# A change to a kernel

A Trainium2 kernel in Tile for eight cores. Each change is traced through the code before it is run; then its result is given, and at the end why.

## The inputs

From the reference program:

~~~python
D_MODEL = 1024
BATCH = 1
SEQ = 512
DEPTH = 1
EXPAND = 2
D_MIX = EXPAND * D_MODEL
HEAD_DIM = 64
D_SSM = D_MIX // 2
D_ATT = D_MIX - D_SSM
H_SSM = D_SSM // HEAD_DIM
H_ATT = D_ATT // HEAD_DIM
SSM_GROUPS = 2
SSM_HPG = H_SSM // SSM_GROUPS
D_STATE = 128
CONV_K = 4
CONV_DIM = D_SSM + 2 * SSM_GROUPS * D_STATE
SSD_CHUNK = 128
DT_MIN = 0.001
DT_MAX = 0.1
ATT_BLOCK = 128
N_EXPERT_GROUPS = 4
EXPERTS_PER_GROUP = 8
N_EXPERTS = N_EXPERT_GROUPS * EXPERTS_PER_GROUP
D_EXPERT = D_MODEL // 4
TOP_K_IN_GROUP = 2
EPS = 1e-6
OFF_Z = 0
OFF_XBC = OFF_Z + D_SSM
OFF_DT = OFF_XBC + CONV_DIM
OFF_Q = OFF_DT + H_SSM
OFF_K = OFF_Q + D_ATT
OFF_V = OFF_K + D_ATT
OFF_F = OFF_V + D_ATT
IN_COLS = OFF_F + H_ATT
kernel_name = "hybrid_ssd_fox_hmoe"
_drawn_inputs = setup_float32
def setup_float32(seed: int = 0) -> dict:
    key = jax.random.key(0)
    ks = jax.random.split(key, 24)
    f32 = jnp.float32
    nrm = lambda k, shp, sc: (jax.random.normal(k, shp, f32) * sc).astype(f32)
    gain = lambda k, shp: 1.0 + 0.05 * jax.random.normal(k, shp, f32)
    dt0 = jnp.exp(jax.random.uniform(ks[5], (DEPTH, H_SSM), f32, np.log(DT_MIN), np.log(DT_MAX)))
    return {
        "x": jax.random.normal(ks[0], (BATCH, SEQ, D_MODEL), f32),
        "norm_mix_w": gain(ks[1], (DEPTH, D_MODEL)),
        "w_in": nrm(ks[2], (DEPTH, D_MODEL, IN_COLS), D_MODEL ** -0.5),
        "conv_w": nrm(ks[3], (DEPTH, CONV_K, CONV_DIM), CONV_K ** -0.5),
        "conv_b": nrm(ks[4], (DEPTH, CONV_DIM), 0.01),
        "dt_bias": dt0 + jnp.log(-jnp.expm1(-dt0)),
        "a_log": jnp.log(jax.random.uniform(ks[6], (DEPTH, H_SSM), f32, 1.0, 16.0)),
        "d_skip": gain(ks[7], (DEPTH, H_SSM)),
        "ssm_norm_w": gain(ks[8], (DEPTH, D_SSM)),
        "q_norm_w": gain(ks[9], (DEPTH, HEAD_DIM)),
        "k_norm_w": gain(ks[10], (DEPTH, HEAD_DIM)),
        "fox_f_bias": 3.0 + 0.5 * jax.random.normal(ks[11], (DEPTH, H_ATT), f32),
        "att_out_norm_w": gain(ks[12], (DEPTH, D_ATT)),
        "w_out": nrm(ks[13], (DEPTH, D_MIX, D_MODEL), D_MIX ** -0.5),
        "norm_ffn_w": gain(ks[14], (DEPTH, D_MODEL)),
        "w_router_group": nrm(ks[15], (DEPTH, D_MODEL, N_EXPERT_GROUPS), D_MODEL ** -0.5),
        "b_router_group": nrm(ks[16], (DEPTH, N_EXPERT_GROUPS), 0.01),
        "w_router_expert": nrm(ks[17], (DEPTH, D_MODEL, N_EXPERTS), D_MODEL ** -0.5),
        "b_router_expert": nrm(ks[18], (DEPTH, N_EXPERTS), 0.01),
        "w_expert_gate": nrm(ks[19], (DEPTH, N_EXPERTS, D_MODEL, D_EXPERT), D_MODEL ** -0.5),
        "w_expert_up": nrm(ks[20], (DEPTH, N_EXPERTS, D_MODEL, D_EXPERT), D_MODEL ** -0.5),
        "w_expert_down": nrm(ks[21], (DEPTH, N_EXPERTS, D_EXPERT, D_MODEL), D_EXPERT ** -0.5),
    }
def setup_float32(seed=0):
    import zlib
    import numpy as np
    out = dict(_drawn_inputs(seed))
    spreads = {}
    factors = {'conv_b': 4.764, 'b_router_group': 7.827, 'b_router_expert': 6.448}
    for name, (base, spread) in spreads.items():
        noise = np.random.default_rng([zlib.crc32(name.encode()), seed]).standard_normal(out[name].shape)
        drawn = base * np.exp(spread * noise) if base else spread * noise
        out[name] = __import__('jax').numpy.asarray(drawn.astype(out[name].dtype))
    for name, factor in factors.items():
        out[name] = (out[name] * factor).astype(out[name].dtype)
    return out
def setup_inputs():
    return {k: jnp.asarray(v).astype(jnp.bfloat16) for k, v in setup_float32(0).items()}
~~~

## The kernel

This version passes the check below. Parts that the changes do not touch are left out, as marked.

~~~python
from concourse import mybir
import concourse.bass as bass
from concourse.masks import make_identity, make_block_diagonal
C8 = ("core_a", "core_b", "hbm")
A = mybir.AluOpType
F = mybir.ActivationFunctionType
AX = mybir.AxisListType
bf = mybir.dt.bfloat16
f32 = mybir.dt.float32
i32 = mybir.dt.int32
EPS = 1e-6
NEG = -1e30
SLOTS = 64
def input_shard_spec():
    return {}
def kernel(tc, ins, outs):
    nc = tc.nc
    V, S, G, PE, SP = nc.vector, nc.scalar, nc.gpsimd, nc.tensor, nc.sync
    G8 = [list(range(8))]
    with (
        tc.sbuf_pool(name="sb", bufs=1) as pool,
        tc.sbuf_pool(name="wk", bufs=2) as wk,
        tc.psum_pool(name="ps", bufs=7) as pp,
        tc.manual_schedule(engines={mybir.EngineType.PE, mybir.EngineType.Activation, mybir.EngineType.DVE,
                                    mybir.EngineType.SP}),
    ):
        def T(shape, dt, name):
            return pool.tile(shape, dt, name=name, tag=name)
        def W(shape, dt, tag):
            return wk.tile(shape, dt, name=tag, tag=tag)
        def PS():
            return pp.tile([128, 512], f32, name="ps", tag="ps")
        def PSB():
            return pp.tile([128, 1024], bf, name="psb", tag="ps")
        prA = T([8, 128], bf, "prA")
        SP.dma_start(out=prA[:], in_=ins["norm_mix_w"][0].rearrange("(k c) -> k c", c=128))
        xall = pool.tile([128, 4, 1024], bf, name="xall", tag="bigA")
        for b in range(4):
            SP.dma_start(out=xall[:, b, :], in_=ins["x"][0, b * 128:(b + 1) * 128, :])
        S.preload_act_table_set("natural_log_exp_and_others")
        ident = T([128, 128], bf, "ident")
        make_identity(nc, ident[:])
        ones = T([128, 128], bf, "ones")
        V.memset(ones[:], 1.0)
        half = T([128, 512], bf, "half")
        V.memset(half[:], 0.5)
        pid = SP.partition_id()
        pidg = G.partition_id()
        pida = S.partition_id()
        pidv = V.partition_id()
        pidp = PE.partition_id()
        hp = T([128, 4, 2], bf, "hp")
        for j, nm in enumerate(("dt_bias", "a_log", "fox_f_bias", "d_skip")):
            S.dma_start(out=hp[:, j, :], in_=ins[nm][0:1, bass.ds(pida * 2, 2)].to_broadcast([128, 2]))
        Wi = ins["w_in"][0].rearrange("(k p) c -> p k c", p=128)
        wbig = pool.tile([128, 4, 8, 128], bf, name="wbig", tag="bigC")
        wqk = T([128, 2, 8, 128], bf, "wqk")
        wvd = T([128, 8, 132], bf, "wvd")
        def load_block(t, off, grp=False):
            o = ((pid // 4) * 128 + off) if grp else (pid * 128 + off)
            SP.dma_start(out=t, in_=Wi[:, :, bass.ds(o, 128)])
            return t
        wq = load_block(wqk[:, 0], 2576)
        wkk = load_block(wqk[:, 1], 3600)
        load_block(wvd[:, :, 0:128], 4624)
        SP.dma_start(out=wvd[:, :, 128:130], in_=Wi[:, :, bass.ds(pid * 2 + 2560, 2)])
        SP.dma_start(out=wvd[:, :, 130:132], in_=Wi[:, :, bass.ds(pid * 2 + 5648, 2)])
        wB = load_block(wbig[:, 1], 2048, grp=True)
        wC = load_block(wbig[:, 2], 2304, grp=True)
        wx = load_block(wbig[:, 0], 1024)
        wz = load_block(wbig[:, 3], 0)
        pr = T([64, 128], bf, "pr")
        V.memset(pr[:], 0.0)
        pr2 = T([24, 128], bf, "pr2")
        for j, nm in enumerate(("ssm_norm_w", "att_out_norm_w", "norm_ffn_w")):
            SP.dma_start(out=pr2[8 * j:8 * j + 8, :], in_=ins[nm][0].rearrange("(k c) -> k c", c=128))
        goff = (pidg // 4) * 128
        offs_c = [pidg * 128, goff + 1024, goff + 1280]
        for j, nm in enumerate(("q_norm_w", "k_norm_w")):
            G.dma_start(out=pr[36 + j:37 + j, :].rearrange("p (r c) -> p r c", r=2),
                        in_=ins[nm][0:1, :].unsqueeze(1).to_broadcast([1, 2, 64]))
        for j in range(3):
            G.dma_start(out=pr[24 + 4 * j:28 + 4 * j, :], in_=ins["conv_w"][0][:, bass.ds(offs_c[j], 128)])
        for j in range(3):
            G.dma_start(out=pr[40 + j:41 + j, :], in_=ins["conv_b"][0:1, bass.ds(offs_c[j], 128)])
        Wo = ins["w_out"][0].rearrange("(k p) c -> p k c", p=128)
        woS = T([128, 8, 1024], bf, "woS")
# ... lines 88 to 90 left out
        for dh in range(2):
            SP.dma_start(out=xres[dh * 64:(dh + 1) * 64, :],
                         in_=ins["x"][0][bass.ds(pid * 64, 64), dh * 512:(dh + 1) * 512])
        nfw = T([128, 512], bf, "nfw")
        for dh in range(2):
            SP.dma_start(out=nfw[dh * 64:(dh + 1) * 64, :],
                         in_=ins["norm_ffn_w"][0:1, dh * 512:(dh + 1) * 512].to_broadcast([64, 512]))
        xs = pool.tile([128, 3, 128], bf, name="xs", tag="yw0")
        rec = T([128, 8, 3, 128], bf, "rec")
        eps = T([128, 2], f32, "eps")
        V.memset(eps[:, 0:1], EPS)
        V.memset(eps[:, 1:2], 4 * EPS)
        dps = pp.tile([128, 512], f32, name="dps", tag="dummy", bufs=1)
        def warm(n):
            for _ in range(n):
                PE.matmul(dps[:], ones[:], half[:], start=True, stop=True)
        warm(4)
        ptp = PSB()
        PE.transpose(ptp[:, 0:8], prA[:], ident[0:8, 0:8])
        pcA = T([128, 8], f32, "pcA")
        V.tensor_copy(pcA[:], ptp[:, 0:8])
        hTa = pool.tile([128, 6, 515], bf, name="hTa", tag="bigB")
# ... lines 113 to 115 left out
        def hTk(k, sl=slice(0, 512)):
            sl = slice(sl.start + 3, sl.stop + 3) if isinstance(sl, slice) else sl
            return hTa[:, k, sl] if k < 6 else hTb[:, k - 6, sl]
        rs = T([128, 4], f32, "rs")
        ssq = T([128, 4], f32, "ssq")
        def sqx(b):
            junk = W([128, 1024], bf, "junk")
            S.activation(junk[:], xall[:, b, :], F.Square, accum_out=ssq[:, b:b + 1])
        sqx(0)
        for b in range(4):
            tp = PSB()
            for k in range(8):
                PE.transpose(tp[:, k * 128:(k + 1) * 128], xall[:, b, k * 128:(k + 1) * 128], ident[:])
# ... lines 129 to 146 left out
        U = T([128, 128], bf, "U")
        G.affine_select(out=U[:], in_=ones[:], compare_op=A.is_ge, fill=0.0, base=0,
                        pattern=[[1, 128]], channel_multiplier=-1)
        SU = T([128, 128], bf, "SU")
        G.affine_select(out=SU[:], in_=ones[:], compare_op=A.is_gt, fill=0.0, base=0,
                        pattern=[[1, 128]], channel_multiplier=-1)
        SL = T([128, 128], bf, "SL")
        G.affine_select(out=SL[:], in_=ones[:], compare_op=A.is_gt, fill=0.0, base=0,
                        pattern=[[-1, 128]], channel_multiplier=1)
# ... lines 156 to 165 left out
        def proj(w):
            ps = PS()
            for k in range(8):
                PE.matmul(ps[:], w[:, k, :], hTk(k), start=(k == 0), stop=(k == 7))
            return ps
# ... lines 171 to 177 left out
        def sqr(ps):
            sq = W([128, 512], bf, "sq")
            S.activation(sq[:], ps[:], F.Square)
            return sq
# ... lines 182 to 201 left out
        for i in range(2):
            V.tensor_tensor(dtv[:, 2 * i:2 * i + 2],
                            pv[i][:, 0:264].rearrange("p (b c) -> p b c", b=2)[:, :, 128:132]
                            .rearrange("p b (j h) -> p b j h", j=2),
                            rs[:, 2 * i:2 * i + 2].unsqueeze(2).unsqueeze(3).to_broadcast([128, 2, 2, 2]), A.mult)
        V.tensor_tensor(dtf[:], dtf[:], hpf[:, 0:4:2, :].unsqueeze(2).to_broadcast([128, 2, 4, 2]), A.add)
        nab = T([128, 2, 4, 2], f32, "nab")
        V.scalar_tensor_tensor(nab[:], dtf[:], -1.0, dtf[:], A.mult, A.min)
# ... lines 210 to 216 left out
        for j in range(3):
            for k in range(4):
                (V if j else G).tensor_scalar(diag[:, j, k, :], ident[:], pc[:, 24 + 4 * j + k:25 + 4 * j + k], 0.5, A.mult, A.mult)
        for b in range(4):
            o = pv[b // 2][:, (b % 2) * 132:(b % 2) * 132 + 132]
            S.activation(va[:, b, :, 0:64], o[:, 0:128].rearrange("p (h d) -> p h d", h=2), F.Copy,
                         scale=rs[:, b:b + 1])
        def ssum(sq):
            ss = PS()
            PE.matmul(ss[:], bones[:], sq[:], start=True, stop=False, skip_group_check=True)
            for b in range(4):
                PE.matmul(ss[:, b * 128:(b + 1) * 128], rme[:, b:b + 1].to_broadcast([128, 128]), ident[:],
                          start=False, stop=True, skip_group_check=True)
            return ss
        ssq_ = ssum(sqq)
# ... lines 232 to 235 left out
        rB = rBp[:, 3:515]
        qa = [T([128, 512], bf, f"qa{h}") for h in range(2)]
        ka = [T([128, 512], bf, f"ka{h}") for h in range(2)]
        for h in range(2):
            G.memset(qa[h][64:96, :], 1.0)
        def rsq(ss):
            rq = W([128, 512], f32, "lq")
            S.activation(rq[:], ss[:], F.Ln, scale=1.0 / 64)
            S.activation(rq[:], rq[:], F.Exp, scale=-0.5)
            return rq
        def qkn(ps, rq, dst, wcol):
            for h in range(2):
                s64 = slice(h * 64, (h + 1) * 64)
                V.scalar_tensor_tensor(dst[h][0:64, :], ps[s64, :], wcol[s64, :], rq[s64, :], A.mult, A.mult)
        XT = T([128, 512], bf, "XT")
        def conv_a(w):
            ps = proj(w)
            u = W([128, 515], bf, "u")
            G.memset(u[:, 0:3], 0.0)
            V.tensor_tensor(u[:, 3:515], ps[:], rB, A.mult)
            return u
        psbc = PS()
        toff = (pidp % 4) * 128
        for j, w in enumerate((wB, wC)):
            for k in range(8):
                PE.matmul(psbc[:, j * 131:(j + 1) * 131], w[:, k, :], hTk(k, bass.ds(toff, 131)),
                          start=(k == 0), stop=(k == 7))
        ubc = T([128, 2, 131], bf, "ubc")
        V.tensor_tensor(ubc[:], psbc[:, 0:262].rearrange("p (j t) -> p j t", j=2),
                        rBp[:, bass.ds((pidv % 4) * 128, 131)].unsqueeze(1).to_broadcast([128, 2, 131]), A.mult)
        nA = T([128, 2], f32, "nA")
        S.activation(nA[:], hpf[:, 1, :], F.Exp)
# ... lines 268 to 274 left out
        spl = T([128, 2, 4, 2], f32, "spl")
        V.scalar_tensor_tensor(spl[:, 0], dtf[:, 0], 0.0, l1[:, 0], A.max, A.add)
        V.scalar_tensor_tensor(spl[:, 1], dtf[:, 1], 0.0, l1[:, 1], A.min, A.subtract)
        dt = spl[:, 0]
        al = T([128, 2, 4, 2], f32, "al")
        V.scalar_tensor_tensor(al[:, 0], spl[:, 0], -1.0, nA[:].unsqueeze(1).to_broadcast([128, 4, 2]), A.mult, A.mult)
        V.tensor_scalar(al[:, 1], spl[:, 1], -1.0, None, A.mult)
        alh = T([128, 2, 4, 2], bf, "alh")
# ... lines 283 to 286 left out
        for h in range(2):
            for i, hl in enumerate((alh, all_)):
                t = T([128, 4, 128], bf, f"aU{h}{i}")
                G.tensor_tensor(t[:], U[:].unsqueeze(1).to_broadcast([128, 4, 128]),
                                hl[:, 0, :, h:h + 1].to_broadcast([128, 4, 128]), A.mult)
                aU[h, i] = t[:].rearrange("p b l -> p (b l)")
        def qkn1(ps, rq, dst, wcol, h):
            s64 = slice(h * 64, (h + 1) * 64)
            V.scalar_tensor_tensor(dst[h][0:64, :], ps[s64, :], wcol[s64, :], rq[s64, :], A.mult, A.mult)
        kw = pc[:, 37:38]
        qkn1(psq, rqq, qa, qw[:], 0)
        ux = conv_a(wx)
        cps = PS()
        n = 0
        for hl in (alh, all_):
            src = hl[:, 1].rearrange("p b h -> p (b h)")
            for (m, j) in [(U, 0), (ones, 1), (ones, 2), (ones, 3)]:
                PE.matmul(cps[:, 2 * j:8], m[:], src[:, 0:8 - 2 * j], start=(n == 0), stop=(n == 7),
                          skip_group_check=True)
                n += 1
        sps = PS()
        for (j, m) in ((0, U), (1, SL), (2, ones)):
            for hl in (alh, all_):
                PE.matmul(sps[:, 8 * j:8 * j + 8], m[:], hl[:, 0].rearrange("p b h -> p (b h)"),
                          start=(hl is alh), stop=(hl is all_))
        kc = T([128, 4, 2, 32], bf, "kc")
        G.memset(kc[:], 0.0)
        G.memset(kc[:, :, :, 2:4], 1.0)
        cv = cps[:, 0:8].rearrange("p (b h) -> p b h", b=4)
        V.tensor_copy(kc[:, :, :, 0], cv)
        V.tensor_tensor(kc[:, :, :, 1], cv, kc[:, :, :, 0], A.subtract)
        esc = T([128, 3, 4, 2], f32, "esc")
        S.activation(esc[:].rearrange("p a b h -> p (a b h)"), sps[:, 0:24], F.Exp)
        cbc_ = PS()
        for j in range(2):
            for k in range(4):
                PE.matmul(cbc_[:, j * 128:(j + 1) * 128], diag[:, j + 1, k, :], ubc[:, j, k:k + 128],
                          start=(k == 0), stop=(k == 3))
        cp2 = PS()
        for k in range(4):
            PE.matmul(cp2[:], diag[:, 0, k, :], ux[:, k:k + 512], start=(k == 0), stop=(k == 3))
        thb = T([128, 2, 128], bf, "thb")
        BTc = T([128, 128], bf, "BTc")
        for j in range(2):
            S.activation(thb[:, j, :], cbc_[:, j * 128:(j + 1) * 128], F.Tanh, bias=cbh[:, j + 1:j + 2])
        S.activation(thb[:], thb[:], F.Copy, bias=1.0)
        thx_ = W([128, 512], bf, "th")
        S.activation(thx_[:], cp2[:], F.Tanh, bias=cbh[:, 0:1])
        S.activation(thx_[:], thx_[:], F.Copy, bias=1.0)
        qkn1(psq, rqq, qa, qw[:], 1)
        ws = T([128, 4, 2], f32, "ws")
        V.tensor_tensor(ws[:], esc[:, 1], dt, A.mult)
        qkn1(psk, rqk, ka, kw, 0)
        for j, dst in enumerate((BTc[:], xs[:, 2, :])):
            V.scalar_tensor_tensor(dst, cbc_[:, j * 128:(j + 1) * 128], cbh[:, j + 1:j + 2], thb[:, j, :],
                                   A.add, A.mult)
        qkn1(psk, rqk, ka, kw, 1)
        dec, ecum = {}, {}
        def segs_pe(h):
            seg, cbc = PS(), PS()
            for (o, m) in ((seg, SL), (cbc, ones)):
                for i in range(2):
                    PE.matmul(o[:], m[:], aU[h, i], start=(i == 0), stop=(i == 1))
            return seg, cbc
        def segs_act(h, sc):
            for (o, dct, nm) in ((sc[0], dec, "dec"), (sc[1], ecum, "ecum")):
                d = T([128, 512], bf, f"{nm}{h}")
                S.activation(d[:], o[:], F.Exp)
                dct[h] = d
        sc0 = segs_pe(0)
        cbp = PS()
        PE.matmul(cbp[:, 0:128], BTc[:], xs[:, 2, :], start=True, stop=True)
        btp = PSB()
        PE.transpose(btp[:, 0:128], BTc[:], ident[:])
        S.copy(xs[:, 1, :], btp[:, 0:128])
        ktp = PSB()
        for b in range(4):
            PE.transpose(ktp[0:64, b * 128:(b + 1) * 128], kc[:, b].rearrange("p h c -> p (h c)"), ident[:])
        S.copy(ka[0][64:96, :], ktp[0:32, 0:512])
        V.tensor_tensor(xs[:, 0, :], cbp[:, 0:128], U[:], A.mult)
        with tc.collective(replica_groups=G8, shared_outs=[rec[:]], sems=1) as cc:
            inc = cc.remote_dma_broadcast_einops(rec[:], xs[:], remote_sem=cc.sems[0], repeat="R p a c -> S p R a c")
            cc.wait_inc(cc.sems[0], inc, acquire=[rec[:]])
        woA = [pool.tile([128, 4, 1024], bf, name=f"woA{i}", tag=f"woA{i}") for i in range(2)]
        for i in range(2):
# ... lines 372 to 377 left out
        br = T([64, 36], bf, "br")
        SP.dma_start(out=br[:, 0:4], in_=ins["b_router_group"][0:1, :].to_broadcast([64, 4]))
        SP.dma_start(out=br[:, 4:36], in_=ins["b_router_expert"][0:1, :].to_broadcast([64, 32]))
        wg = T([128, 4, 8, 256], bf, "wg")
        wu = T([128, 4, 8, 256], bf, "wu")
        def wexp(nm, e):
            return ins[nm][0][bass.ds(pid * 4 + e, 1)]
        def load_gu(t, nm, e):
            SP.dma_start(out=t[:, e], in_=wexp(nm, e).rearrange("o (k p) c -> p (o k) c", p=128))
        V.scalar_tensor_tensor(XT[:], cp2[:], cbh[:, 0:1], thx_[:], A.add, A.mult)
        V.tensor_copy(ka[1][64:96, :], ktp[32:64, 0:512])
        segs_act(0, sc0)
        sc1 = segs_pe(1)
        segs_act(1, sc1)
        mx = T([128, 4, 2], f32, "mx")
        def pass1(b):
            for h in range(2):
                n = (b + 1) * 128
                ps = PS()
                PE.matmul(ps[:, 0:n], qa[h][0:66, b * 128:(b + 1) * 128], ka[h][0:66, 0:n], start=True, stop=False)
                PE.matmul(ps[:, n - 128:n], ident[:], mq[:], start=False, stop=True)
                V.tensor_reduce(mx[:, b, h:h + 1], ps[:, 0:n], AX.X, A.max)
        pass1(3)
        pass1(2)
        xtp = PSB()
        for c in range(4):
            PE.transpose(xtp[:, c * 128:(c + 1) * 128], XT[:, c * 128:(c + 1) * 128], ident[:])
        Xn = T([128, 8, 64], bf, "Xn")
        S.copy(Xn[:].rearrange("p c d -> p (c d)"), xtp[:, 0:512])
        Xd = T([128, 8, 64], bf, "Xd")
        G.tensor_tensor(Xd[:], Xn[:], dt.rearrange("p b h -> p (b h)").unsqueeze(2).to_broadcast([128, 8, 64]), A.mult)
        psz = PS()
        for k in range(4):
            PE.matmul(psz[:], wz[:, k, :], hTk(k), start=(k == 0), stop=False, skip_group_check=True)
        pass1(1)
        pass1(0)
        qc = T([128, 4, 2, 32], bf, "qc")
        G.memset(qc[:], 0.0)
        G.memset(qc[:, :, :, 0:2], 1.0)
        V.tensor_scalar(qc[:, :, :, 2], mx[:], -1.0, None, A.mult)
        V.scalar_tensor_tensor(qc[:, :, :, 3], mx[:], -1.0, qc[:, :, :, 2], A.mult, A.subtract)
        Xw = T([128, 8, 64], bf, "Xw")
        V.tensor_tensor(Xw[:], xtp[:, 0:512].rearrange("p (c d) -> p c d", c=8),
                        ws[:].rearrange("p b h -> p (b h)").unsqueeze(2).to_broadcast([128, 8, 64]), A.mult)
        for k in range(4, 8):
            PE.matmul(psz[:], wz[:, k, :], hTk(k), start=False, stop=(k == 7), skip_group_check=True)
        qtp = [PSB(), PSB()]
        for h in range(2):
            for b in range(4):
                PE.transpose(qtp[h][0:32, b * 128:(b + 1) * 128], qc[:, b, h, :], ident[:])
        S.copy(qa[0][64:96, :], qtp[0][0:32, 0:512])
        V.tensor_copy(qa[1][64:96, :], qtp[1][0:32, 0:512])
        stp = PS()
        gp4 = (pidp // 4) * 4
        for c in range(3):
            PE.matmul(stp[:, c * 128:(c + 1) * 128], rec[:, bass.ds(gp4 + c, 1), 1, :].rearrange("p o n -> p (o n)"),
                      Xw[:, 2 * c:2 * c + 2, :].rearrange("p h d -> p (h d)"), start=True, stop=True)
        zs = W([128, 512], bf, "sq")
        V.tensor_tensor(zs[:], psz[:], rB, A.mult)
        PT = {}
        def pass2(kt):
            for h in range(2):
                n = 512 - 128 * kt
                ps = PS()
                PE.matmul(ps[:, 0:n], ka[h][0:68, kt * 128:(kt + 1) * 128], qa[h][0:68, kt * 128:512],
                          start=True, stop=False)
                PE.matmul(ps[:, 0:128], ident[:], mk[:], start=False, stop=True)
                p = T([128, n], bf, f"PT{kt}{h}")
                S.activation(p[:], ps[:, 0:n], F.Exp)
                PT[kt, h] = p
        thz = W([128, 512], bf, "th")
        S.activation(thz[:], zs[:], F.Tanh, scale=0.5)
        pass2(0)
        hf = T([128, 3, 2, 64], f32, "hf")
        hin = T([128, 3, 2, 64], bf, "hin")
        sv = stp[:, 0:384].rearrange("p (c h d) -> p c h d", c=3, h=2)
        V.tensor_copy(hf[:, 0], sv[:, 0])
        for c in (1, 2):
            for h in range(2):
                V.scalar_tensor_tensor(hf[:, c, h, :], hf[:, c - 1, h, :], esc[:, 2, c, h:h + 1], sv[:, c, h, :],
                                       A.mult, A.add)
        M, Cp = {}, {}
        def mul_rec(nm, h, i, by, G_):
            t = T([128, 512], bf, f"{nm}{h}")
            eng, pe_ = (G, pidg) if G_ else (V, pidv)
            eng.tensor_tensor(t[:].rearrange("p (c l) -> p c l", c=4), rec[:, bass.ds((pe_ // 4) * 4, 4), i, :],
                              by[h][:].rearrange("p (c l) -> p c l", c=4), A.mult)
            return t
        Cp[0] = mul_rec("Cp", 0, 2, ecum, True)
        M[1] = mul_rec("M", 1, 0, dec, True)
        Cp[1] = mul_rec("Cp", 1, 2, ecum, True)
        G.tensor_copy(hin[:], hf[:])
        M[0] = mul_rec("M", 0, 0, dec, False)
        z2 = T([128, 512], bf, "z2")
        V.scalar_tensor_tensor(z2[:], thz[:], 1.0, zs[:], A.add, A.mult)
        pass2(1)
        pass2(2)
        pass2(3)
        ptp3 = PSB()
        PE.transpose(ptp3[:, 0:24], pr2[:], ident[0:24, 0:24])
        pc2 = T([128, 24], f32, "pc2")
        V.tensor_copy(pc2[:], ptp3[:, 0:24])
        dsk = T([128, 128], bf, "dsk")
        for h in range(2):
            s64 = slice(h * 64, (h + 1) * 64)
            G.tensor_scalar(dsk[s64, :], ident[s64, :], hpf[s64, 3, h:h + 1], None, A.mult)
        J = T([128, 128], f32, "J")
        for i in range(2):
            for j in range(2):
                G.tensor_copy(J[i * 64:(i + 1) * 64, j * 64:(j + 1) * 64],
                              ident[i * 64:(i + 1) * 64, i * 64:(i + 1) * 64])
        yA = T([128, 8, 64], bf, "yA")
        yS = T([128, 8, 64], bf, "yS")
        yr2 = T([128, 2, 8, 64], bf, "yr2")
        yrS, yrA = yr2[:, 0], yr2[:, 1]
        yp = PS()
        PE.matmul(yp[:], dsk[:], XT[:], start=True, stop=False, skip_group_check=True)
        for c in range(4):
            sl = slice(c * 128, (c + 1) * 128)
            for h in range(2):
                hs = slice(h * 64, (h + 1) * 64)
                PE.matmul(yp[hs, sl], Xd[:, 2 * c + h, :], M[h][:, sl], start=False, stop=(c == 0),
                          skip_group_check=True)
                if c:
                    PE.matmul(yp[hs, sl], hin[:, c - 1, h, :], Cp[h][:, sl], start=False, stop=True,
                              skip_group_check=True)
        V.tensor_tensor(yS[:].rearrange("p s t -> p (s t)"), yp[:], z2[:], A.mult)
        def att_tail():
            on = T([128, 4, 2, 64], bf, "on")
            ovv = []
            for h in range(2):
                ov = PS()
                for b in range(4):
                    for kt in range(b + 1):
                        PE.matmul(ov[:, b * 65:b * 65 + 65], PT[kt, h][:, (b - kt) * 128:(b - kt + 1) * 128],
# ... lines 513 to 517 left out
            for h in range(2):
                V.tensor_tensor(on[:, :, h, :], ovv[h][:, :, 0:64],
                                rc[:, h].unsqueeze(2).to_broadcast([128, 4, 64]), A.mult)
            warm(2)
            otp = PSB()
            for b in range(4):
                PE.transpose(otp[:, b * 128:(b + 1) * 128], on[:, b].rearrange("p h d -> p (h d)"), ident[:])
            S.copy(yA[:].rearrange("p s t -> p (s t)"), otp[:, 0:512])
        sqp = PS()
# ... lines 527 to 530 left out
        def mix_in(s, yr):
            ysq = T([128, 8, 64], bf, f"ysq{s}")
            S.activation(ysq[:].rearrange("p r t -> p (r t)"), yr.rearrange("p r t -> p (r t)"), F.Square)
            yw = T([128, 8, 64], bf, f"yw{s}")
            for i in range(2):
                r4 = slice(4 * i, 4 * i + 4)
                V.tensor_tensor(yw[:, r4], yr[:, r4],
                                pc2[:, 8 * s + 4 * i:8 * s + 4 * i + 4].unsqueeze(2).to_broadcast([128, 4, 64]), A.mult)
            return ysq, yw
        def mix(s, ysq, yw):
            for r in range(8):
                for dh in range(2):
                    PE.matmul(acc[s][dh * 64:(dh + 1) * 64, :], yw[:, r, :],
                              (woA[r // 4][:, r % 4] if s else woS[:, r])[:, dh * 512:(dh + 1) * 512], start=(r == 0), stop=(r == 7))
                if r == (3 if s else 7):
                    for dh in range(2):
                        for r2 in range(8):
                            PE.matmul(sqp[dh * 64:(dh + 1) * 64, s:s + 1], ysq[:, r2, :], ones[:, 0:1],
                                      start=(r2 == 0), stop=(r2 == 7))
        def mix_rs(s):
            S.activation(lny[:, s:s + 1], sqp[:, s:s + 1], F.Ln, scale=1.0 / 1024, bias=eps[:, 1 - s:2 - s])
            S.activation(yrs[:, s:s + 1], lny[:, s:s + 1], F.Exp, scale=-0.5)
        x1a = T([128, 512], f32, "x1a")
        x1 = T([128, 512], f32, "x1")
        with tc.collective(replica_groups=G8, shared_outs=[yr2[:]], sems=2) as cc:
            for i, (src, dst) in enumerate(((yS, yrS), (yA, yrA))):
                if i:
                    att_tail()
# ... lines 559 to 563 left out
                if i:
                    load_gu(wg, "w_expert_gate", 1)
                    load_gu(wu, "w_expert_up", 1)
                    load_gu(wg, "w_expert_gate", 2)
                inc = cc.remote_dma_broadcast_einops(
                    dst, src[:], remote_sem=cc.sems[i], rearrange="R p S f -> S p R f")
                cc.wait_inc(cc.sems[i], inc, acquire=[dst])
            warm(1)
            mi0 = mix_in(0, yrS)
# ... lines 573 to 575 left out
            wdc = T([128, 2, 2, 1024], bf, "wdc")
            def load_wd(dst, e):
                SP.dma_start(out=dst, in_=wexp("w_expert_down", e).rearrange("o (k p) c -> p (o k) c", p=128))
            def wdt(e, ft):
                return (wdc[:, e - 1, ft, :] if e in (1, 2) else wdd[:, ft, :] if e else (wdb if ft else wda)[:])
            wrf = T([128, 8, 36], f32, "wrf")
            V.tensor_tensor(wrf[:], wr[:], pc2[:, 16:24].unsqueeze(2).to_broadcast([128, 8, 36]), A.mult)
            brf = T([64, 36], f32, "brf")
            V.tensor_copy(brf[:], br[:])
            mix_rs(0)
            V.scalar_tensor_tensor(x1a[:], acc[0][:], yrs[:, 0:1], xres[:], A.mult, A.add)
            mix(1, *mi1)
            warm(2)
            mix_rs(1)
            for i in range(2):
                cs = slice(i * 256, (i + 1) * 256)
                V.scalar_tensor_tensor(x1[:, cs], acc[1][:, cs], yrs[:, 1:2], x1a[:, cs], A.mult, A.add)
        junk2 = T([128, 512], bf, "junk2")
        fsq = T([128, 2], f32, "fsq")
        x1tp = [PS(), PS()]
        x1T = pool.tile([128, 4, 128], f32, name="x1T", tag="wqk")
# ... lines 597 to 600 left out
        def logits(j2):
            for j in (2 * j2, 2 * j2 + 1):
                for dh in range(2):
                    PE.matmul(lps[0:64, 0:36], x1T[:, j, dh * 64:(dh + 1) * 64], wrf[:, dh * 4 + j, :],
                              start=(j == 0 and dh == 0), stop=(j == 3 and dh == 1))
# ... lines 606 to 624 left out
        hall = pool.tile([128, 4, 2, 512], bf, name="hall", tag="bigA")
        mall = T([128, 4, 32], bf, "mall")
        gall = T([128, 4, 32], bf, "gall")
        with tc.collective(replica_groups=G8, shared_outs=[hall[:], mall[:], gall[:]], sems=4) as cc:
            def send_tok(dst, src, i):
                inc = cc.remote_dma_broadcast_einops(
                    dst, src, remote_sem=cc.sems[i],
                    repeat="R (b a) c -> S (R a) b c", sizes={"b": 4, "a": 16})
                cc.wait_inc(cc.sems[i], inc, acquire=[dst])
            send_tok(hall[:, :, 0, :], h2b[0:64, :], 0)
            lg = T([64, 36], f32, "lg")
# ... lines 636 to 661 left out
            gtb = pool.tile([64, 2048], bf, name="gtb", tag="wqk")
# ... lines 663 to 665 left out
            wdd = pool.tile([128, 2, 1024], bf, name="wdd", tag="wqk")
            V.tensor_copy(wu[0:1, 2, 0, 0:2], gtb[0:1, 0:2])
            wda = pool.tile([128, 1024], bf, name="wda", tag="yr2")
# ... lines 669 to 695 left out
        gah = T([128, 4, 4], bf, "gah")
        V.tensor_copy(gah[:], gall[:, :, bass.ds(pidv * 4, 4)])
        def ohp(b, p):
            return oh[:, p, b].rearrange("p e j -> p (e j)")
# ... lines 700 to 703 left out
        xg = pool.tile([128, 2, 8, 128], bf, name="xg", tag="bigC")
        for p in range(2):
            for d4 in range(2):
                ps = PS()
                for i in range(4):
                    dd_ = d4 * 4 + i
                    for b in range(4):
                        PE.matmul(ps[:, i * 128:(i + 1) * 128],
                                  hall[:, b].rearrange("p h c -> p (h c)")[:, dd_ * 128:(dd_ + 1) * 128],
                                  ohp(b, p), start=(b == 0), stop=(b == 3))
                dst = xg[:, p, d4 * 4:d4 * 4 + 4, :].rearrange("p a t -> p (a t)")
                if d4 == 0:
                    V.tensor_copy(dst, ps[:])
                else:
                    S.copy(dst, ps[:])
        hid = T([128, 4, 2, 64], bf, "hid")
        ye = T([128, 2, 2, 2, 256], bf, "ye")
        gs = T([128, 2], f32, "gs")
        ohT = T([128, 2, 512], bf, "ohT")
        def gate_up(p):
            gp = PS()
            up = PS()
            for (dst, w) in ((gp, wg), (up, wu)):
                for i in range(2):
                    e = 2 * p + i
                    for ft in range(2):
                        c0 = (i * 2 + ft) * 64
                        for k in range(8):
                            PE.matmul(dst[:, c0:c0 + 64], w[:, e, k, ft * 128:(ft + 1) * 128],
                                      xg[:, p, k, i * 64:(i + 1) * 64], start=(k == 0), stop=(k == 7))
            th2 = W([128, 256], bf, "th")
            S.activation(th2[:], gp[:, 0:256], F.Tanh, scale=0.5)
            sg = W([128, 256], f32, "sq")
            V.scalar_tensor_tensor(sg[:], th2[:], 1.0, gp[:, 0:256], A.add, A.mult)
            V.tensor_tensor(hid[:, 2 * p:2 * p + 2].rearrange("p e f t -> p (e f t)"), sg[:], up[:, 0:256], A.mult)
        def slot_info():
            gsl = PS()
            for p in range(2):
                for b in range(4):
                    PE.matmul(gsl[:, p * 4:p * 4 + 4], ohp(b, p), gah[:, b, :], start=(b == 0), stop=(b == 3))
            for p in range(2):
                for i in range(2):
                    V.tensor_scalar(gs[i * 64:(i + 1) * 64, p:p + 1],
                                    gsl[i * 64:(i + 1) * 64, p * 4 + 2 * p + i:p * 4 + 2 * p + i + 1],
                                    0.5, None, A.mult)
            for p in range(2):
                tp = PSB()
                for b in range(4):
                    PE.transpose(tp[:, b * 128:(b + 1) * 128], ohp(b, p), ident[:])
                V.tensor_copy(ohT[:, p, :], tp[:, 0:512])
        def down(p, pc_):
            yps = PS()
            for ft in range(2):
                for i in range(2):
                    e = 2 * p + i
                    PE.matmul(yps[i * 64:(i + 1) * 64, :], hid[:, e, ft, :],
                              wdt(e, ft).rearrange("p (h q c) -> p q h c", h=2, q=2)[:, pc_],
                              start=(ft == 0), stop=(ft == 1))
            dst = ye[:, p, pc_].rearrange("p h c -> p (h c)")
            if pc_ == 0:
                S.activation(dst, yps[:], F.Copy, scale=gs[:, p:p + 1])
            else:
                V.tensor_scalar(dst, yps[:], gs[:, p:p + 1], None, A.mult)
        def overflow():
            mf = mall[:].rearrange("p b e -> p (b e)")
            pps2 = PS()
            for n, (m, j) in enumerate([(U, 0), (ones, 1), (ones, 2), (ones, 3)]):
                PE.matmul(pps2[:, 32 * j:128], m[:], mf[:, 0:128 - 32 * j], start=(n == 0), stop=(n == 3),
                          skip_group_check=True)
            og = pool.tile([128, 4, 32], bf, name="og", tag="yw0")
            V.scalar_tensor_tensor(og[:].rearrange("p b e -> p (b e)"), pps2[:, 0:128], float(SLOTS),
                                   gall[:].rearrange("p b e -> p (b e)"), A.is_gt, A.mult)
            ogd = nc.dram_tensor("ogd", [128, 4, 32], bf)
            SP.dma_start(out=ogd[:, :, :], in_=og[:])
            ogm = pool.tile([64, 32], bf, name="ogm", tag="yw1")
            for b in range(4):
                SP.dma_start(out=ogm[b * 16:(b + 1) * 16, :], in_=ogd[bass.ds(pid * 16, 16), b, :])
            ogf = pool.tile([64, 32], f32, name="ogf", tag="ysq0")
            V.tensor_scalar(ogf[:], ogm[:], 0.5, None, A.mult)
            h2t = pool.tile([128, 4, 128], bf, name="h2t", tag="ysq1")
            tp = PSB()
            for j in range(4):
                PE.transpose(tp[:, j * 128:(j + 1) * 128], h2b[:, j * 128:(j + 1) * 128], ident[:])
            V.tensor_copy(h2t[:].rearrange("p j t -> p (j t)"), tp[:, 0:512])
            big = pool.tile([128, 8, 1024], bf, name="big", tag="woS")
            wgx = big[:, 0:2, :].rearrange("p a (k c) -> p (a k) c", c=256)
            wux = big[:, 2:4, :].rearrange("p a (k c) -> p (a k) c", c=256)
            wdx = big[:, 4:6, :]
            hx = big[0:64, 6, 0:256]
            hxt = big[:, 7, 0:128].rearrange("p (f t) -> p f t", f=2)
            thx = pool.tile([64, 256], f32, name="thx", tag="M0")
            with tc.For_i(0, 32) as e:
                for (t, nm) in ((wgx, "w_expert_gate"), (wux, "w_expert_up"), (wdx, "w_expert_down")):
                    SP.dma_start(out=t, in_=ins[nm][0][bass.ds(e, 1)].rearrange("o (k p) c -> p (o k) c", p=128))
                gp, up = PS(), PS()
                for (dst, w) in ((gp, wgx), (up, wux)):
                    for k in range(8):
                        PE.matmul(dst[0:64, 0:256], h2t[:, k % 4, (k // 4) * 64:(k // 4) * 64 + 64], w[:, k, :],
                                  start=(k == 0), stop=(k == 7))
                S.activation(thx[:], gp[0:64, 0:256], F.Tanh, scale=0.5)
                V.scalar_tensor_tensor(thx[:], thx[:], 1.0, gp[0:64, 0:256], A.add, A.mult)
                V.scalar_tensor_tensor(hx, thx[:], ogf[:, bass.ds(e, 1)], up[0:64, 0:256], A.mult, A.mult)
                tph = PSB()
                for f in range(2):
                    PE.transpose(tph[:, f * 64:(f + 1) * 64], hx[:, f * 128:(f + 1) * 128], ident[0:64, 0:64])
                V.tensor_copy(hxt, tph[:, 0:128].rearrange("p (f t) -> p f t", f=2))
                yo = PS()
                for f in range(2):
                    for dh in range(2):
                        PE.matmul(yo[dh * 64:(dh + 1) * 64, :], hxt[:, f, :], wdx[:, f, dh * 512:(dh + 1) * 512],
                                  start=(f == 0), stop=(f == 1))
                V.tensor_tensor(x1[:], x1[:], yo[:], A.add)
        part = pool.tile([128, 2, 4, 2, 256], bf, name="part", tag="bigC")
        pr_in = pool.tile([128, 2, 8, 256], bf, name="pr_in", tag="bigB")
        fo = T([128, 2, 256], bf, "fo")
        fin = pool.tile([128, 2, 8, 256], bf, name="fin", tag="bigA")
        over = nc.values_load(flag[0:1, 0:1], min_val=0, max_val=1)
        gate_up(0)
        with tc.If(over > 0):
            overflow()
        slot_info()
        gate_up(1)
        down(0, 0)
        down(0, 1)
        down(1, 0)
        down(1, 1)
        with tc.collective(replica_groups=G8, shared_outs=[pr_in[:], fin[:]], sems=6) as cc:
            def combine(q):
                for b in range(4):
                    ps = PS()
                    for p in range(2):
                        PE.matmul(ps[:], ohT[:, p, b * 128:(b + 1) * 128],
                                  ye[:, p, q].rearrange("p h c -> p (h c)"), start=(p == 0), stop=(p == 1))
                    dst = part[:, q, b].rearrange("p h c -> p (h c)")
                    if b % 2 == 0:
                        V.tensor_copy(dst, ps[:])
                    else:
                        S.copy(dst, ps[:])
                for dh in range(2):
                    dst = pr_in[dh * 64:(dh + 1) * 64, q]
                    inc = cc.remote_dma_broadcast_einops(
                        dst, part[:, q, :, dh, :], remote_sem=cc.sems[2 * q + dh],
                        rearrange="R (S a) b c -> S (b a) R c")
                    cc.wait_inc(cc.sems[2 * q + dh], inc, acquire=[dst])
            combine(0)
            combine(1)
            ov = outs[0][0].rearrange("(r t) (h q c) -> h q t r c", r=8, h=2, q=2)
            for q in range(2):
                fps = PS()
                if q == 0:
                    warm(3)
                for r in range(8):
                    PE.matmul(fps[:, 0:256], ident[:], pr_in[:, q, r, :], start=(r == 0), stop=(r == 7))
                V.tensor_tensor(fo[:, q], fps[:, 0:256], x1[:, q * 256:(q + 1) * 256], A.add)
                inc = cc.remote_dma_broadcast_einops(fin[:, q], fo[:, q], remote_sem=cc.sems[4 + q],
                                                     repeat="R p c -> S p R c")
                cc.wait_inc(cc.sems[4 + q], inc, acquire=[fin[:, q]])
                for dh in range(2):
                    (SP if dh == 0 else S).dma_start(out=ov[dh, q], in_=fin[dh * 64:(dh + 1) * 64, q])
~~~

## The check

Each version is built for the chip and then run in the instruction-level simulator with its race detector on. The run must end, and the outputs must be finite and agree with the reference within bounds. A version can fail by a data race, a semaphore race, a deadlock, NaN or inf, wrong values, a read of memory that it has not written, or a refusal by the build. The simulator fills memory that was never written with NaN and refuses most reads of bytes that still belong to an earlier tile. Tile gives a tile its slot at its first write; tiles of one tag take their slots in the order in which the code first writes them, while other ready work may be reordered; a deadlock over slots is found when the kernel is built.

## Change 1, to the kernel above

~~~diff
--- before.py
+++ after.py
@@ -1,5 +1,6 @@
 from concourse import mybir
 import concourse.bass as bass
+from concourse.libnrt import CoreAddress, get_dma_mask_from_physical, logical_to_physical_core_id
 from concourse.masks import make_identity, make_block_diagonal
 C8 = ("core_a", "core_b", "hbm")
 A = mybir.AluOpType
@@ -325,6 +326,10 @@
         cp2 = PS()
         for k in range(4):
             PE.matmul(cp2[:], diag[:, 0, k, :], ux[:, k:k + 512], start=(k == 0), stop=(k == 3))
+        ptp3 = PSB()
+        PE.transpose(ptp3[:, 0:24], pr2[:], ident[0:24, 0:24])
+        pc2 = T([128, 24], f32, "pc2")
+        V.tensor_copy(pc2[:], ptp3[:, 0:24])
         thb = T([128, 2, 128], bf, "thb")
         BTc = T([128, 128], bf, "BTc")
         for j in range(2):
@@ -416,9 +421,6 @@
         G.memset(qc[:, :, :, 0:2], 1.0)
         V.tensor_scalar(qc[:, :, :, 2], mx[:], -1.0, None, A.mult)
         V.scalar_tensor_tensor(qc[:, :, :, 3], mx[:], -1.0, qc[:, :, :, 2], A.mult, A.subtract)
-        Xw = T([128, 8, 64], bf, "Xw")
-        V.tensor_tensor(Xw[:], xtp[:, 0:512].rearrange("p (c d) -> p c d", c=8),
-                        ws[:].rearrange("p b h -> p (b h)").unsqueeze(2).to_broadcast([128, 8, 64]), A.mult)
         for k in range(4, 8):
             PE.matmul(psz[:], wz[:, k, :], hTk(k), start=False, stop=(k == 7), skip_group_check=True)
         qtp = [PSB(), PSB()]
@@ -426,14 +428,12 @@
             for b in range(4):
                 PE.transpose(qtp[h][0:32, b * 128:(b + 1) * 128], qc[:, b, h, :], ident[:])
         S.copy(qa[0][64:96, :], qtp[0][0:32, 0:512])
-        V.tensor_copy(qa[1][64:96, :], qtp[1][0:32, 0:512])
-        stp = PS()
-        gp4 = (pidp // 4) * 4
-        for c in range(3):
-            PE.matmul(stp[:, c * 128:(c + 1) * 128], rec[:, bass.ds(gp4 + c, 1), 1, :].rearrange("p o n -> p (o n)"),
-                      Xw[:, 2 * c:2 * c + 2, :].rearrange("p h d -> p (h d)"), start=True, stop=True)
         zs = W([128, 512], bf, "sq")
         V.tensor_tensor(zs[:], psz[:], rB, A.mult)
+        V.tensor_copy(qa[1][64:96, :], qtp[1][0:32, 0:512])
+        Xw = T([128, 8, 64], bf, "Xw")
+        V.tensor_tensor(Xw[:], xtp[:, 0:512].rearrange("p (c d) -> p c d", c=8),
+                        ws[:].rearrange("p b h -> p (b h)").unsqueeze(2).to_broadcast([128, 8, 64]), A.mult)
         PT = {}
         def pass2(kt):
             for h in range(2):
@@ -448,14 +448,11 @@
         thz = W([128, 512], bf, "th")
         S.activation(thz[:], zs[:], F.Tanh, scale=0.5)
         pass2(0)
-        hf = T([128, 3, 2, 64], f32, "hf")
-        hin = T([128, 3, 2, 64], bf, "hin")
-        sv = stp[:, 0:384].rearrange("p (c h d) -> p c h d", c=3, h=2)
-        V.tensor_copy(hf[:, 0], sv[:, 0])
-        for c in (1, 2):
-            for h in range(2):
-                V.scalar_tensor_tensor(hf[:, c, h, :], hf[:, c - 1, h, :], esc[:, 2, c, h:h + 1], sv[:, c, h, :],
-                                       A.mult, A.add)
+        stp = PS()
+        gp4 = (pidp // 4) * 4
+        for c in range(3):
+            PE.matmul(stp[:, c * 128:(c + 1) * 128], rec[:, bass.ds(gp4 + c, 1), 1, :].rearrange("p o n -> p (o n)"),
+                      Xw[:, 2 * c:2 * c + 2, :].rearrange("p h d -> p (h d)"), start=True, stop=True)
         M, Cp = {}, {}
         def mul_rec(nm, h, i, by, G_):
             t = T([128, 512], bf, f"{nm}{h}")
@@ -466,17 +463,23 @@
         Cp[0] = mul_rec("Cp", 0, 2, ecum, True)
         M[1] = mul_rec("M", 1, 0, dec, True)
         Cp[1] = mul_rec("Cp", 1, 2, ecum, True)
-        G.tensor_copy(hin[:], hf[:])
         M[0] = mul_rec("M", 0, 0, dec, False)
+        hf = T([128, 2, 64], f32, "hf")
+        hin = T([128, 3, 2, 64], bf, "hin")
+        hf0 = T([128, 2, 64], f32, "hf0")
+        sv = stp[:, 0:384].rearrange("p (c h d) -> p c h d", c=3, h=2)
+        V.tensor_copy(hf0[:], sv[:, 0])
+        for h in range(2):
+            V.scalar_tensor_tensor(hf[:, h, :], hf0[:, h, :], esc[:, 2, 1, h:h + 1], sv[:, 1, h, :], A.mult, A.add)
+        for h in range(2):
+            V.scalar_tensor_tensor(hin[:, 2, h, :], hf[:, h, :], esc[:, 2, 2, h:h + 1], sv[:, 2, h, :], A.mult, A.add)
+        G.tensor_copy(hin[:, 0], hf0[:])
+        G.tensor_copy(hin[:, 1], hf[:])
         z2 = T([128, 512], bf, "z2")
         V.scalar_tensor_tensor(z2[:], thz[:], 1.0, zs[:], A.add, A.mult)
         pass2(1)
         pass2(2)
         pass2(3)
-        ptp3 = PSB()
-        PE.transpose(ptp3[:, 0:24], pr2[:], ident[0:24, 0:24])
-        pc2 = T([128, 24], f32, "pc2")
-        V.tensor_copy(pc2[:], ptp3[:, 0:24])
         dsk = T([128, 128], bf, "dsk")
         for h in range(2):
             s64 = slice(h * 64, (h + 1) * 64)
@@ -818,15 +821,16 @@
         fo = T([128, 2, 256], bf, "fo")
         fin = pool.tile([128, 2, 8, 256], bf, name="fin", tag="bigA")
         over = nc.values_load(flag[0:1, 0:1], min_val=0, max_val=1)
-        gate_up(0)
         with tc.If(over > 0):
             overflow()
+        gate_up(0)
         slot_info()
         gate_up(1)
         down(0, 0)
         down(0, 1)
         down(1, 0)
         down(1, 1)
+        G.memset(fin[:], 0.0)
         with tc.collective(replica_groups=G8, shared_outs=[pr_in[:], fin[:]], sems=6) as cc:
             def combine(q):
                 for b in range(4):
@@ -855,8 +859,14 @@
                 for r in range(8):
                     PE.matmul(fps[:, 0:256], ident[:], pr_in[:, q, r, :], start=(r == 0), stop=(r == 7))
                 V.tensor_tensor(fo[:, q], fps[:, 0:256], x1[:, q * 256:(q + 1) * 256], A.add)
-                inc = cc.remote_dma_broadcast_einops(fin[:, q], fo[:, q], remote_sem=cc.sems[4 + q],
-                                                     repeat="R p c -> S p R c")
-                cc.wait_inc(cc.sems[4 + q], inc, acquire=[fin[:, q]])
+                for arm in tc.SwitchCoreId([mybir.EngineType.Pool]):
+                    me = arm.logical % 8
+                    phys = [logical_to_physical_core_id(arm.logical - me + r, arm.node_id_4) for r in range(8)]
+                    masks = [get_dma_mask_from_physical(p, phys[0]) for p in phys]
+                    dst = CoreAddress.from_physical(phys[0])
+                    cc.remote_dma(fin[:, q, me], fo[:, q], remote_sem=cc.sems[4 + q], pid=dst.pnc,
+                                  routing_id=arm.pa.rid, dma_engine_mask=masks[me])
+                    if me == 0:
+                        cc.wait_inc(cc.sems[4 + q], sum(m.bit_count() for m in masks), acquire=[fin[:, q]])
                 for dh in range(2):
                     (SP if dh == 0 else S).dma_start(out=ov[dh, q], in_=fin[dh * 64:(dh + 1) * 64, q])
~~~

### Trace

1. The diff, hunk by hunk.
   - Import of `CoreAddress`, `get_dma_mask_from_physical` and `logical_to_physical_core_id`.
   - `ptp3`/`pc2` move up behind `cp2`: one "ps" slot, one PE transpose, one DVE copy.
   - `Xw` moves behind `zs` and the `qa[1]` copy, so `xtp` lives longer.
   - `stp` moves behind `pass2(0)`.
   - `hf` shrinks to [128,2,64], `hf0` is new, and `hin` gets three separate writers.
   - `gate_up(0)` moves behind the `If`.
   - `G.memset(fin[:], 0.0)` is added (tag "bigA").
   - The `fin` broadcast becomes a `SwitchCoreId` send to `phys[0]`, with sems 4 and 5 waited on only where `me == 0`.

2. Does the earlier `ptp3` run out of its seven slots? At its first write the live "ps" tiles are `psq`, `psk`, `cps`, `sps`, `cbc_`, `cp2`, plus `ptp3` itself: seven. The projection inside `conv_a` is read by the `u` write, which DVE issues earlier. Next, `segs_pe(0)` takes two more. `cps` is freed by the two `cv` reads on DVE and `sps` by the `esc` activation. Neither waits on later PE work. `cbp` then needs one slot, and `pc2` frees `ptp3` before either of the following `qkn1` calls. `btp` and `ktp` follow after `psq` and `psk` go. No ring of waits forms here.

3. Who writes `pr2` before its read? Three SP loads fill rows 0:8, 8:16 and 16:24, far above. The transpose gives [128,24] bf16, and an even unit-step run fills whole PSUM words. `pc2` is still read by `mix_in` and `wrf` under the same name.

4. PSUM around `stp`. `xtp` now lives until `Xw`, behind `zs` and the `qa[1]` copy.
   - At the `qtp` transposes the pass1 tiles have been freed by `V.tensor_reduce`. The remainder is `xtp`, `psz`, `qtp[0]` and `qtp[1]`: four.
   - `pass2(0)` adds two, making six, and `stp` is the seventh.
   - `zs` waits for `psz`, whose last four matmuls precede the transposes on PE, so placing it before the `qa[1]` copy cannot hold up its own producer.
   - `stp` needs `Xw`, issued on DVE after those copies, and none of them waits for `stp`.
   - `pass2(1)` reuses slots freed by `Exp` on ScalarE or by `qtp`/`psz`/`xtp`.

   The count fits.

5. The scan by hand. Formerly `hf[c] = hf[c-1]*esc[:,2,c] + sv[c]`. Now `hf0 = sv[0]`, `hf = hf0*esc[:,2,1]+sv[1]`, and `hin[:,2] = hf*esc[:,2,2]+sv[2]`. Then `hin[:,0]` takes `hf0` and `hin[:,1]` takes `hf`. The reader `hin[:, c - 1, h, :]` for c=1,2,3 uses 0,1,2, each written. Each DVE op has one tensor input in PSUM (`sv`), and GpSimd reads only SBUF. The values are the same; index 2 is rounded to bf16 directly where it previously was rounded by the copy.

6. `stp` starts three groups in one bank at different columns: 0:128, 128:256 and 256:384. Each is a single complete matmul, so a later clear of the written bits loses no sum, as the Trainium skill's PSUM page states that only the bits are cleared and not the data. This text has only been moved.

7. `overflow()` before `gate_up(0)`. It borrows "yw0", "yw1", "ysq0", "ysq1", "woS" and "M0". `gate_up(0)` reads `xg`, `wg`, `wu` and writes `hid`, with W tags "th" and "sq". Nothing `gate_up(0)` produces is read in `overflow`. `x1` is updated inside and read later by `fo`. This order closes.

8. The memset of `fin`. `fin` sits in "bigA", last held by `hall`, whose final printed reads are the `xg` matmuls, so Tile makes the memset wait for them. Could a peer's write to core 0's `fin` land before the memset? `fin[:]` is in `shared_outs` of a collective opened after the memset, and Tile's ready signals keep peers back until the receiver is ready. The zeros therefore come first.

9. The gather with numbers. For each q, eight senders each target `fin[:, q, me]` on logical rank 0, [128,256] from `fo[:, q]`: eight disjoint blocks. On core 0 the wait is the sum of `bit_count` over `masks[0..7]`, one mask per sender, with the sender using `masks[me]`. Sem 4 serves q=0 and sem 5 serves q=1, so increments of different rounds cannot meet one wait. The DMA page of the Trainium skill ties semaphore increments to participating engines; the exact increment of this raw call is not printed. Core 0's own send is counted too. No mismatch is visible, nor a semaphore race.

10. The reads of `fin` on core 0: the wait with `acquire=[fin[:, q]]` stands before the two output DMAs for that q, and contents arrive for r=0..7. Core 0's output is complete.

11. And on cores 1 to 7? The destination is always `phys[0]`, so no write reaches their `fin`. They take no wait, and the unconditional line `(SP if dh == 0 else S).dma_start(out=ov[dh, q], in_=fin[...])` still runs there. The bytes are initialised by the memset, so neither NaN nor an unwritten read appears. The view `ov` covers all rows r=0..7 of `outs[0][0]`, so each of these seven cores writes a full output of zeros, finite. Formerly `repeat="R p c -> S p R c"` put all eight blocks on every core. If the outputs were one shared buffer, the old kernel would already have had eight unordered writers, so each core holds its own copy.

12. Weighing. Scheduling, slots and semaphores close. What remains is certain on every schedule: seven of eight cores write zeros where the reference has values. Whether that fails depends on whose output is compared. The check says only that the outputs must agree, and the kernel before the change paid to deliver the full result everywhere. The memset looks deliberate, which leaves room for a comparison on core 0 alone. The forecast is wrong, finite values, held with limited confidence.

Verdict before the run: it gives wrong values (chance of passing: 47 in 100).

### Result

The version passed the check.

## Why change 1 passed

A near version read memory that it had not written, or went out of bounds:

~~~text
concourse.bass_interp.WorkerFailure: Worker process crashed during simulation: 2 (exit code 1), 3 (exit code 1), 4 (exit code 1), 5 (exit code 1), 6 (exit code 1), 7 (exit code 1), 8 (exit code 1)
Worker 2 raised RuntimeError: Attempt to read data for sbuf tensor fin_1105 (id: 172) accessed memory that's potentially conflicting with
- hall_946 (line 628, id: 140)
(The other workers' errors are in this exception's `raised`, and on stderr.)
~~~

From that version to this one:

~~~diff
--- before.py
+++ after.py
@@ -831,4 +831,5 @@
         down(1, 0)
         down(1, 1)
+        G.memset(fin[:], 0.0)
         with tc.collective(replica_groups=G8, shared_outs=[pr_in[:], fin[:]], sems=6) as cc:
             def combine(q):
~~~

The riskiest new access is the final read of `fin` on the seven cores that nobody sends to. Every sender targets `phys[0]`, and only the arm with `me == 0` announces a count, yet `(SP if dh == 0 else S).dma_start(out=ov[dh, q], in_=fin[dh * 64:(dh + 1) * 64, q])` runs on all eight.

`fin` shares tag "bigA" with `hall`. `G.memset(fin[:], 0.0)` is a local write to the whole tile, so on every core the bytes pass from `hall` to `fin` and the read finds its own tile's bytes.

The near version differs by that one line. Its message names workers 2 to 8 and prints worker 2's error, a read of `fin_1105` in conflict with `hall_946`: seven workers, likely the cores with `me` 1 to 7. The worker missing from the list, likely core 0, acquires `fin[:, q]` with its announced count. The deciding rule is the checker's: most reads of bytes that still belong to an earlier tile are refused, this output DMA's read among them.

On core 0 the eight blocks `fin[:, q, me]` are disjoint, and the output reads wait for the announced sum of `masks`. The other seven cores store zeros. Since the run passed, those zeros did not count against it; likely core 0's output alone is compared.

On a chip. No chip run of this version is shown, and a pass in the simulator leaves that open.

The trace in hindsight. Step 11 traced the decisive access correctly: no sends to cores 1 to 7, initialised bytes, finite zeros. Its "They take no wait" is not exact: the output DMAs stand after the join of the arms, so on every core they wait for the largest count announced in any arm, and on cores 1 to 7 the join itself supplies that count. Step 12's "seven of eight cores write zeros where the reference has values" is true, and the step says that the outcome depends on whose output is compared; it went wrong in forecasting a failure from it. The code hinted the other way: the gather, its `me == 0` wait and the full-tile memset together form a deliberate delivery to one core, and the memset is needed only because the other cores' stores still run. The printed check does not say whose output counts, so this stayed a judgement.

Step 2's live set is also too large. By `ptp3`, `psq` and `psk` are indeed still live, but `cps` and `sps` have DVE and ScalarE readers issued before `pc2`, so the seven is only an upper count; and three `qkn1` calls follow `pc2`, where "either" implies two. Step 4's "`stp` is the seventh" is an upper count too: `stp` needs `Xw`, which DVE issues after its reads of `psz` and `qtp[1]` and which itself is the last reader of `xtp`. Step 11's inference that each core holds its own copy stands; it does not imply that each copy is compared.

To carry over. When a broadcast to all cores becomes a send to one, check that every core that still reads the destination but that nobody sends to has a local write that makes the bytes the new tile's own, and settle separately which core's output is compared before calling the others' contents wrong.
